# A change to a kernel

A Trainium2 kernel in raw Bass. Each change is traced through the code before it is run; then its result is given, and at the end why.

## The inputs

From the reference program:

~~~python
D_MODEL = 1024
BATCH = 1
SEQ = 512
DEPTH = 1
DEC_BATCH = 8
DEC_SEQ = 1
PAST_LEN = 512
PAGE_SIZE = 128
SSD_HEADS = 16
SSD_HEAD_DIM = 64
SSD_WIDTH = SSD_HEADS * SSD_HEAD_DIM
SSD_GROUPS = 2
SSD_STATE = 128
SSD_CONV = 4
SSD_CONV_DIM = SSD_WIDTH + 2 * SSD_GROUPS * SSD_STATE
SSD_CHUNK = 128
SC_WIDTH = 512
SC_CONV = 3
SB_HEADS = 8
SB_HEAD_DIM = 64
SB_WIDTH = SB_HEADS * SB_HEAD_DIM
SB_BLOCK = 128
SB_BIAS_INIT = -6.0
N_BRANCHES = 3
D_FF = 2816
EPS = 1e-6
IN_SPLITS = (N_BRANCHES * D_MODEL, SSD_WIDTH, SSD_CONV_DIM, SSD_HEADS,
             SC_WIDTH, SC_WIDTH, SC_WIDTH, SB_WIDTH, SB_WIDTH, SB_WIDTH)
IN_COLS = sum(IN_SPLITS)
kernel_name = "hybrid_ssd_shortconv_stickbreaking_macaron_step"
~~~

The reference program's inputs, by name, type and shape:

~~~text
x_prompt: float32 [1, 512, 1024]
x_sample: float32 [8, 1, 1024]
cache_sb_k: float32 [1, 40, 128, 8, 64]
cache_sb_v: float32 [1, 40, 128, 8, 64]
page_table: int32 [8, 4]
state_ssd: float32 [1, 8, 16, 64, 128]
state_ssd_conv: float32 [1, 8, 3, 1536]
state_sc_conv: float32 [1, 8, 2, 512]
ffn1_norm: float32 [1, 1024]
ffn1_w_gate: float32 [1, 1024, 2816]
ffn1_w_up: float32 [1, 1024, 2816]
ffn1_w_down: float32 [1, 2816, 1024]
mix_norm: float32 [1, 1024]
w_in: float32 [1, 1024, 8720]
gate_bias: float32 [1, 3072]
ssd_conv_w: float32 [1, 4, 1536]
ssd_conv_b: float32 [1, 1536]
ssd_dt_bias: float32 [1, 16]
ssd_a_log: float32 [1, 16]
ssd_d: float32 [1, 16]
ssd_norm: float32 [1, 1024]
sc_conv_w: float32 [1, 3, 512]
sb_q_norm: float32 [1, 64]
sb_k_norm: float32 [1, 64]
sb_logit_bias: float32 [1, 8]
w_proj_a: float32 [1, 1024, 1024]
w_proj_b: float32 [1, 512, 1024]
w_proj_c: float32 [1, 512, 1024]
w_out: float32 [1, 1024, 1024]
ffn2_norm: float32 [1, 1024]
ffn2_w_gate: float32 [1, 1024, 2816]
ffn2_w_up: float32 [1, 1024, 2816]
ffn2_w_down: float32 [1, 2816, 1024]
~~~

## The kernel

This version passes the check below. Parts that the changes do not touch are left out, as marked.

~~~python
from contextlib import ExitStack
import concourse.bass as bass
from concourse import mybir
F32 = mybir.dt.float32
F32R = mybir.dt.float32r
I32 = mybir.dt.int32
ALU = mybir.AluOpType
ACT = mybir.ActivationFunctionType
AX_X = mybir.AxisListType.X
ds = bass.ds
P = 128
D = 1024
NP = 512
NS = 8
T = NP + NS
# ... lines 16 to 20 left out
HD = 64
SB_HEADS = 8
SB_T = SB_HEADS * HD // P
PAGES = 4
SSD_HEADS = 16
SSD_T = SSD_HEADS * HD // P
GROUPS = 2
GT = SSD_T // GROUPS
CH = NP // P
XBC_T = SSD_T + 2 * GROUPS
# ... lines 31 to 51 left out
SLOTS = 4
# ... lines 53 to 65 left out
SCORE_AT = [0, 512, 1024, 896]
SCORE_W = [512, 384, 256, 128]
SCORES = 1280
SCORE_PARTS = (slice(640, SCORES), slice(0, 640))
# ... lines 70 to 72 left out
        self.sem, self.n = sem, n
    def now(self, i, k=0):
        return self.n * i + (self.n + k + 1)
    def before(self, i, k=0):
# ... lines 77 to 79 left out
        self.eng, self.sem, self.n, self.step = eng, sem, 0, 0
# ... lines 81 to 89 left out
def build(nc, ins, outs):
    ctx = ExitStack()
    with ctx:
# ... lines 93 to 112 left out
        after = sb("after", [P, P])
# ... lines 114 to 121 left out
        sb_bias = sb("sb_bias", [P, SB_HEADS])
        ssd_cols = sb("ssd_cols", [P, 2, SSD_T])
# ... lines 124 to 126 left out
        table = sb("table", [1, NS * PAGES], I32)
        ps = ctx.enter_context(nc.psum_tensor("ps", [P, 8, 512], F32))
# ... lines 129 to 146 left out
        zs, yb, yc, xb, qdec, dt_t, la_t, end_branch = plan(
            0, ("zs", [P, SSD_T, T], F32), ("yb", [P, SC_T, T], F32), ("yc", [P, SB_T, T], F32),
            ("xb", [P, XBC_T, 3 + T], F32), ("qdec", [P, SB_T, NS], F32), ("dt_t", [SSD_HEADS, T], F32),
            ("la_t", [SSD_HEADS, T], F32))
        ysq, ysum, _ = plan(4 * T * (SSD_T + SB_T + SC_T), ("ysq", [P, 2, T], F32), ("ysum", [P, GROUPS, T], F32))
        qr, kr, vr, qh, kh, v_tok, zb, lg, spl, strict, spl_hi, spl_lo, _ = plan(
            end_branch, ("qr", [P, T], F32), ("kr", [P, T], F32), ("vr", [P, T], F32), ("qh", [P, T], F32),
            ("kh", [P, T], F32), ("v_tok", [P, CH, P], F32), ("zb", [P, 2, SCORES], F32),
            ("lg", [P, 2, SCORES], F32), ("spl", [P, 2, SCORES], F32), ("strict", [P, P], F32),
            ("spl_hi", [P, 2, SCORES], F32R), ("spl_lo", [P, 2, SCORES], F32R))
        pages, q_row, qb, zd, lgd, spd, end_sample = plan(
            end_branch, ("pages", [P, SLOTS, PAGES, 512], F32), ("q_row", [SB_T * NS, P], F32),
            ("qb", [P, SB_T, NS, P], F32), ("zd", [P, PAGES, NS, SB_HEADS], F32),
            ("lgd", [P, PAGES, NS, SB_HEADS], F32), ("spd", [P, PAGES, NS, SB_HEADS], F32))
        expand, own, own_v, token_rows, wd4, at_ = plan(
            end_sample - 4 * 3 * 256 - 4 * NS * 512, ("expand", [SSD_HEADS, SSD_T, P], F32),
            ("own", [P, SB_HEADS, HD], F32), ("own_v", [P, NS // SLOTS, SB_HEADS * HD], F32),
            ("token_rows", [P, SLOTS], F32), ("wd4", [P, PAGES, SLOTS * SB_HEADS], F32))
        assert at_ <= end_sample - 4 * 3 * 256
        (bt, ct, dt_tok, la_tok, cs_tok, to_end, ch_dec, cs_t, sprev, scprev, cdec, ctmp, dtda, dtda_t, xdd, bc_row,
         sel_1, _) = plan(
            end_sample, ("bt", [P, GROUPS, NP], F32), ("ct", [P, GROUPS, NP], F32),
# ... lines 169 to 172 left out
            ("ctmp", [P, XBC_T, NS], F32), ("dtda", [P, SSD_T, 2, NS], F32), ("dtda_t", [SSD_HEADS, 2, NS], F32),
            ("xdd", [P, SSD_T, NS], F32), ("bc_row", [2 * GROUPS * NS, P], F32),
            ("sel_1", [SSD_HEADS, P], F32R))
        (sctail, b_tok, cb, xd, xde, hin, gbuf, csc, state, stmp, outer, bb, cbb, ydec, scx, sel_0, end_ssd) = plan(
            end_branch, ("sctail", [P, SC_T, 2 + NS], F32), ("b_tok", [P, GROUPS, CH, P], F32), ("cb", [P, GROUPS, NP], F32),
            ("xd", [P, 2, CH, P], F32), ("xde", [P, CH, P], F32),
            ("hin", [P, CH + 1, P], F32), ("gbuf", [P, 2, NP], F32), ("csc", [P, 2, NP], F32),
# ... lines 180 to 185 left out
        def x_tile(t):
            return xb[:, t, 0:NP]
        x_kept = nc.dram_tensor("x_kept", (P, DT, T), F32, kind="Internal").ap()
        bc_kept = nc.dram_tensor("bc_kept", (2 * GROUPS * NS, P), F32, kind="Internal").ap()
# ... lines 190 to 242 left out
        w_ready = signal("w_ready", 2)
        pv_done = signal("pv_done", 2)
# ... lines 245 to 259 left out
        wd4_ready = signal("wd4_ready", 1)
# ... lines 261 to 263 left out
        pvd_done = signal("pvd_done", SLOTS)
# ... lines 265 to 292 left out
        hin_ready = signal("hin_ready", 2)
        hfin_written = [sem("hfin_written0"), sem("hfin_written1")]
        sel_ready = signal("sel_ready", 4)
        cs_spread = signal("cs_spread", 4)
        seg_ready = signal("seg_ready", 4)
        decay_ready = signal("decay_ready", 4)
        ecs_ready = signal("ecs_ready", 4)
        csc_ready = signal("csc_ready", 4)
        g_ready = signal("g_ready", 4)
        y_summed = signal("y_summed", 2)
        y_ready = signal("y_ready", 2)
# ... lines 304 to 387 left out
        def branches_stored(eng):
            for written in state_written:
                eng.wait_ge(written, 16 * SC_T)
            eng.wait_ge(hfin_written[0], 16 * SSD_T)
# ... lines 392 to 396 left out
        def _(sp):
# ... lines 398 to 432 left out
            def load_pages(cache, i, b):
                for p in range(PAGES):
                    page = sp.value_load(table[0:1, ds(i * (SLOTS * PAGES) + b * PAGES + p, 1)], min_val=0,
# ... lines 436 to 458 left out
            with sp.Fori(0, NS // SLOTS) as i:
                for b in range(SLOTS):
                    sp.wait_ge(pages_used.sem, pages_used.now(NS // SLOTS - 1, b))
                    sp.wait_ge(pvd_done.sem, pvd_done.before(i, b))
# ... lines 463 to 466 left out
            sp.wait_ge(pvd_done.sem, pvd_done.now(NS // SLOTS - 1, SLOTS - 1))
# ... lines 468 to 475 left out
            def load_bc(g, k):
                rows = bc_kept[(GROUPS * k + g) * NS:(GROUPS * k + g + 1) * NS, :]
                sp.dma_start((bb, cbb)[k][:, :, :].rearrange("p b n -> p (b n)"),
                             rows.rearrange("b n -> (b n)").partition_broadcast(P)).then_inc(bc_landed[k], 16)
# ... lines 480 to 489 left out
            sp.dma_start(outs["ssd_conv_p"], xb[:, :, NP:NP + 3]).then_inc(out_written, 16)
            sp.dma_start(outs["ssd_conv_s"][:, :, 2, :], xb[:, :, 3 + NP:3 + T]).then_inc(out_written, 16)
# ... lines 492 to 494 left out
            for t in range(SSD_T):
# ... lines 496 to 501 left out
                if t < SSD_T - 1:
                    load_state(t + 1)
                sp.wait_ge(hin_ready.sem, hin_ready.now(0, t))
# ... lines 505 to 528 left out
        def _(act):
# ... lines 530 to 546 left out
            def ffn_a(n, u_a, o_a):
                def turn(a, i):
                    for j in range(4):
                        m = j // 2
                        h = 2 * i + (2 * a + m)
                        u, o = u_a + 4 * a + j, o_a + 4 * a + j
                        round_unit(u + 1, 4 * i, DT)
                        if a == 0 and j == 0:
                            inverse_rms(2 * (n - 1))
                            act.preload_act_table(ACT.Silu)
                        wait_output(act, o, 4 * i)
                        if j % 2 == 0:
                            nc.scalar.activation(silu[:, :], silu[:, :], ACT.Silu).then_inc(silu_ready, 1)
                        else:
                            nc.scalar.activation(hid_hi[:, ds(h, 1), :], prod[:, :].unsqueeze(1), ACT.Copy
                                                 ).then_inc(hid_hi_ready, 1)
                turn(0, 0)
                with act.Fori(0, FT // 2 - 1) as i:
                    turn(1, i)
# ... lines 566 to 582 left out
            with act.Fori(0, SB_T) as t:
                link.loop(t, 2 + 2 * 2 * 2)
                up = 8 * t
                def rms_inverse(k, dst):
                    act.wait_ge(qk_summed.sem, qk_summed.now(t, k))
                    link(nc.scalar.activation(halves(dst), ps[:, 4 + 2 * k:6 + 2 * k, 0:HALF], ACT.Ln,
                                              bias=eps[:, 0:1], scale=1.0 / HD))
                    nc.scalar.activation(dst, dst, ACT.Exp, scale=-0.5).then_inc(qk_root.sem, 1)
                def softplus_log(e):
                    for n, part in enumerate(SCORE_PARTS):
                        act.wait_ge(z_biased.sem, z_biased.now(t, 2 * e + n))
                        link(nc.scalar.activation(lg[:, e, part], zb[:, e, part], ACT.Abs))
# ... lines 595 to 602 left out
                def weights(e):
                    act.wait_ge(tail_taken.sem, tail_taken.now(t, e))
                    nc.scalar.activation(zb[:, e, :], zb[:, e, :], ACT.Exp).then_inc(w_exped.sem, 1)
# ... lines 606 to 645 left out
            nc.scalar.activation(dtda_t[:, 1, :], la_t[:, NP:T], ACT.Exp).then_inc(prep_a, 1)
# ... lines 647 to 684 left out
            def decays(t, e):
# ... lines 686 to 690 left out
                last.then_inc(seg_ready.sem, 1)
                nc.scalar.activation(csc[:, e, :], ps[:, (6, 4)[e], :], ACT.Exp).then_inc(ecs_ready.sem, 1)
                act.wait_ge(seg_ready.sem, seg_ready.now(0, h))
                nc.scalar.activation(gbuf[:, e, :], gbuf[:, e, :], ACT.Exp, scale=-1.0).then_inc(decay_ready.sem, 1)
            with act.Fori(0, NS // SLOTS) as i:
                def silu_x(b):
                    act.wait_ge(conv_ready.sem, conv_ready.now(i, b))
                    nc.scalar.activation(xb[:, ds(SLOTS * i + b, 1), 0:NP], (sq, sumsq)[b % 2][:, 0:NP].unsqueeze(1),
# ... lines 699 to 708 left out
            def square_y(t):
                act.wait_ge(y_ready.sem, y_ready.now(0, t))
# ... lines 711 to 714 left out
            act.wait_ge(pvd_done.sem, pvd_done.now(NS // SLOTS - 1, SLOTS - 1))
# ... lines 716 to 718 left out
            for t in range(SSD_T):
# ... lines 720 to 722 left out
                if t < SSD_T - 1:
# ... lines 724 to 737 left out
                if t % 2:
                    for n in squares_of(t):
                        if n < SSD_T - 1:
# ... lines 741 to 747 left out
            square_y(SSD_T - 1)
# ... lines 749 to 785 left out
        def _(dve):
# ... lines 787 to 792 left out
            nc.vector.memset(blocks[0:HD, 0:HD], 1.0)
            nc.vector.memset(blocks[HD:P, HD:P], 1.0).then_inc(consts_set, 1)
# ... lines 795 to 804 left out
            def ffn_a(n, u_a, o_a):
                def turn(a, i):
                    for j in range(4):
                        m = j // 2
                        h = 2 * i + (2 * a + m)
                        u, o = u_a + 4 * a + j, o_a + 4 * a + j
                        rest_unit(u + 1, 4 * i, DT)
                        if a == 0 and j == 0:
                            dve.wait_ge(rstd_ready, 2 * n - 1)
                        if j % 2 == 0:
                            wait_unit(dve, u, 4 * i)
                            scaled(halves(silu[:, :]), o).then_inc(acc_read, 1)
                        else:
                            dve.wait_ge(silu_ready, h + (1 + (n - 1) * FT))
                            link(nc.vector.tensor_tensor(silu[:, :], silu[:, :], rstd[:, :], ALU.mult))
                            wait_unit(dve, u, 4 * i)
                            nc.vector.tensor_tensor(halves(prod[:, :]), acc(o), halves(silu[:, :]), ALU.mult
                                                    ).then_inc(acc_read, 1)
                            dve.wait_ge(hid_hi_ready, h + (1 + (n - 1) * FT))
                            nc.vector.tensor_tensor(hid_lo[:, ds(h, 1), :], prod[:, :].unsqueeze(1),
                                                    hid_hi[:, ds(h, 1), :].bitcast(F32), ALU.subtract
                                                    ).then_inc(hid_ready, 1)
                turn(0, 0)
                with dve.Fori(0, FT // 2 - 1) as i:
                    link.loop(i, 2)
                    turn(1, i)
# ... lines 831 to 855 left out
            link(nc.vector.tensor_scalar(qk_g[:, 0:1], qk_g[:, 0:1], HD ** -0.5, None, ALU.mult))
# ... lines 857 to 862 left out
            with dve.Fori(0, SB_T) as t:
# ... lines 864 to 873 left out
                def bias_z(e):
                    dve.wait_ge(scored.sem, scored.now(t, e))
                    for part in SCORE_PARTS:
                        nc.vector.tensor_scalar(zb[:, e, part], flat[:, 2048 + part.start:2048 + part.stop],
# ... lines 878 to 885 left out
                def softplus(e):
                    for n, part in enumerate(SCORE_PARTS):
                        dve.wait_ge(log_ready.sem, log_ready.now(t, 2 * e + n))
                        link(nc.vector.scalar_tensor_tensor(spl[:, e, part], zb[:, e, part], 0.0, lg[:, e, part],
# ... lines 890 to 895 left out
                    link(nc.vector.scalar_tensor_tensor(zb[:, e, :], zb[:, e, :], 0.0, lg[:, e, :], ALU.min,
                                                        ALU.subtract))
                def take_tail(e):
                    dve.wait_ge(tail_summed.sem, tail_summed.now(t, e))
                    nc.vector.tensor_tensor(zb[:, e, :], zb[:, e, :], flat[:, 2048:2048 + SCORES], ALU.subtract
                                            ).then_inc(tail_taken.sem, 1)
                def mask_weights(e):
                    dve.wait_ge(w_exped.sem, w_exped.now(t, e))
                    mask_diagonal(zb[:, e, :], 0)
                    mask_diagonal(zb[:, e, :], 1).then_inc(w_ready.sem, 1)
# ... lines 906 to 914 left out
                link(nc.vector.tensor_copy(qdec[:, ds(t, 1), :], qh[:, NP:T].unsqueeze(1)))
# ... lines 916 to 923 left out
                nc.vector.tensor_copy(v_tok[:, :, :], ps[:, 7, :].rearrange("p (c d) -> p c d", c=CH)
# ... lines 925 to 943 left out
                dve.wait_ge(pv_done.sem, pv_done.now(t, 1))
                nc.vector.tensor_copy(yc[:, ds(t, 1), 0:NP], ps[:, 7:8, :]).then_inc(yc_ready.sem, 1)
# ... lines 946 to 952 left out
            def conv(dst, t):
                link(nc.vector.tensor_scalar(dst, xb[:, t, 0:NP], conv_w[:, 0, t:t + 1], conv_w[:, 4, t:t + 1],
                                             ALU.mult, ALU.add))
                for k in range(1, 4):
                    last = nc.vector.scalar_tensor_tensor(dst, xb[:, t, k:k + NP], conv_w[:, k, t:t + 1], dst,
# ... lines 958 to 975 left out
            nc.vector.tensor_copy(dtda_t[:, 0, :], dt_t[:, NP:T])
# ... lines 977 to 980 left out
            for k in range(GROUPS):
                conv(bt[:, k, :], SSD_T + k).then_inc(bc_conved, 1)
# ... lines 983 to 985 left out
            with dve.Fori(0, NS // SLOTS) as i:
                for b in range(SLOTS):
                    pass_gate(G_PRE + b, SLOTS * i)
                    dve.wait_ge(kq_ready.sem, kq_ready.now(i, b))
                    nc.vector.tensor_reduce(zd[:, :, ds(SLOTS * i + b, 1), :].rearrange("p g o h -> p (g o) h"),
                                            pages[:, b, :, :].rearrange("p g (h d) -> p g h d", d=HD), AX_X, ALU.add
                                            ).then_inc(pages_used.sem, 1)
            dve.wait_ge(pages_used.sem, pages_used.now(NS // SLOTS - 1, SLOTS - 1))
            nc.vector.tensor_tensor(zd[:, :, :, :].rearrange("p g b h -> p (g b) h"),
                                    zd[:, :, :, :].rearrange("p g b h -> p (g b) h"),
                                    sb_bias[:, :].unsqueeze(1).broadcast_to([P, PAGES * NS, SB_HEADS]), ALU.add
# ... lines 997 to 1011 left out
            conv(ct[:, 0, :], SSD_T + GROUPS).then_inc(bc_conved, 1)
            take_gate(U_GATE + G0_PREP, O_GATE + G0_PREP, G0_PREP)
            dve.wait_ge(taild_ready, 1)
            nc.vector.tensor_tensor(zd[:, :, :, :], zd[:, :, :, :],
                                    ps[:, 6, 0:PAGES * NS * SB_HEADS].rearrange("p (g b h) -> p g b h", g=PAGES, b=NS),
                                    ALU.subtract).then_inc(wd_raw, 1)
            rest_unit(U_GATE + G0_PREP + 2, 0, DT)
            conv(ct[:, 1, :], SSD_T + GROUPS + 1).then_inc(bc_conved, 1)
            take_gate(U_GATE + G0_PREP + 1, O_GATE + G0_PREP + 1, G0_PREP + 1)
            dve.wait_ge(prep_p, 3)
            link(nc.vector.tensor_copy(cs_t[:, 0:NP], ps[0:R, 4, :]))
            link(nc.vector.tensor_copy(cs_hi[:, 0:NP], cs_t[:, 0:NP]))
            nc.vector.tensor_tensor(cs_lo[:, 0:NP], cs_t[:, 0:NP], cs_hi[:, 0:NP].bitcast(F32), ALU.subtract
                                    ).then_inc(prep_d, 1)
            nc.vector.tensor_copy(dtda[:, :, :, :], ps[:, 5, 0:SSD_T * 2 * NS].rearrange(
                "p (t k b) -> p t k b", t=SSD_T, k=2)).then_inc(prep_d, 1)
            dve.wait_ge(cdec_ready, 1)
            dve.wait_ge(prep_d, 7)
            nc.vector.tensor_tensor(xdd[:, :, :], cdec[:, 0:SSD_T, :], dtda[:, :, 0, :], ALU.mult).then_inc(xdd_ready, 1)
            dve.wait_ge(bc_turned, 1)
            nc.vector.tensor_copy(bc_row[:, :], ps[0:2 * GROUPS * NS, 6, 0:P]).then_inc(bc_row_ready, 1)
            with dve.Fori(0, NS // SLOTS) as i:
                link.loop(i, 3 * SLOTS)
                dve.wait_ge(wd_ready, 1)
                nc.vector.tensor_copy(wd4[:, :, :].rearrange("p g (b h) -> p g b h", b=SLOTS),
                                      zd[:, :, ds(SLOTS * i, SLOTS), :]).then_inc(wd4_ready.sem, 1)
                for b in range(SLOTS):
# ... lines 1039 to 1041 left out
                    conved = (sq, sumsq)[b % 2][:, 0:NP].unsqueeze(1)
# ... lines 1043 to 1046 left out
                    link(nc.vector.tensor_scalar(conved, xb[:, t, 0:NP], conv_w[:, 0, t], conv_w[:, 4, t], ALU.mult,
                                                 ALU.add))
                    for k in range(1, 4):
                        tap_ = nc.vector.scalar_tensor_tensor(conved, xb[:, t, k:k + NP], conv_w[:, k, t], conved,
# ... lines 1051 to 1056 left out
                dve.wait_ge(pvd_done.sem, pvd_done.now(i, SLOTS - 1))
# ... lines 1058 to 1062 left out
            dve.wait_ge(pvd_done.sem, pvd_done.now(NS // SLOTS - 1, SLOTS - 1))
# ... lines 1064 to 1076 left out
            nc.vector.tensor_copy(yc[:, :, NP:T].rearrange("p t (i b) -> p t i b", i=NS // SLOTS),
# ... lines 1078 to 1081 left out
            dve.wait_ge(zs_ready, SSD_T)
# ... lines 1083 to 1085 left out
            def tile_xd(t):
                dve.wait_ge(xs_turned.sem, xs_turned.now(0, t))
                nc.vector.tensor_tensor(xd[:, t % 2, :, :].rearrange("p c (h d) -> p c h d", h=2),
                                        ps[:, 4, :].rearrange("p (c h d) -> p c h d", c=CH, h=2),
                                        dt_tok[:, :, 2 * t:2 * t + 2].unsqueeze(3).broadcast_to([P, CH, 2, HD]),
                                        ALU.mult).then_inc(xd_ready.sem, 1)
            def tile_states(t):
# ... lines 1093 to 1096 left out
                for c in range(1, CH):
                    link(last)
                    for e in range(2):
                        cols = slice(HD * e, HD * e + HD)
                        last = nc.vector.scalar_tensor_tensor(
                            hin[:, c + 1, cols], hin[:, c, cols], ch_dec[:, c, 2 * t + e:2 * t + e + 1],
                            ps[:, 5, P * c + HD * e:P * c + HD * e + HD], ALU.mult, ALU.add)
                last.then_inc(hin_ready.sem, 1)
            def head_g(t, e):
                dve.wait_ge(decay_ready.sem, decay_ready.now(0, 2 * t + e))
                nc.vector.tensor_tensor(gbuf[:, e, :], gbuf[:, e, :], cb[:, t // GT, :], ALU.mult
                                        ).then_inc(g_ready.sem, 1)
            def tile_y(t):
# ... lines 1110 to 1112 left out
                nc.vector.tensor_tensor(zs[:, t, 0:NP], zs[:, t, 0:NP], x_t, ALU.mult).then_inc(y_ready.sem, 1)
            def sample_y(t):
# ... lines 1115 to 1118 left out
                nc.vector.tensor_tensor(zs[:, t, NP:T], zs[:, t, NP:T], ydec[:, :], ALU.mult
# ... lines 1120 to 1133 left out
            def sc_conv(it):
                nc.vector.tensor_copy(sctail[:, it, :], scx[:, NP:2 + T]).then_inc(sc_tail_copied, 1)
                link(nc.vector.tensor_scalar(prod[:, 0:NP], scx[:, 0:NP], sc_w[:, 0, it:it + 1], None, ALU.mult))
                for n in range(1, 3):
                    link(nc.vector.scalar_tensor_tensor(prod[:, 0:NP], scx[:, n:n + NP], sc_w[:, n, it:it + 1],
                                                        prod[:, 0:NP], ALU.mult, ALU.add))
                link(nc.vector.tensor_scalar(prod[:, NP:T], scx[:, 2 + NP:2 + T], sc_w[:, 2, it:it + 1], None,
                                             ALU.mult))
                for n in range(2):
                    link(nc.vector.scalar_tensor_tensor(prod[:, NP:T], scprev[:, it, n, :],
                                                        sc_w[:, n, it:it + 1], prod[:, NP:T], ALU.mult, ALU.add))
                link(nc.vector.tensor_tensor(prod[:, :], prod[:, :], rstd[:, :], ALU.mult))
            for t in range(SSD_T):
# ... lines 1147 to 1168 left out
            tile_y(SSD_T - 1)
# ... lines 1170 to 1177 left out
            sample_y(SSD_T - 1)
# ... lines 1179 to 1230 left out
        def _(pool):
# ... lines 1232 to 1265 left out
            for src, k in ((sprev[:, :, 1, :], 1), (sprev[:, :, 2, :], 2), (xb[:, :, 3 + NP:3 + T], 3)):
# ... lines 1267 to 1270 left out
            with pool.Fori(0, NS // SLOTS) as i:
                for b in range(SLOTS):
# ... lines 1273 to 1275 left out
                    nc.gpsimd.tensor_tensor(tiles, tiles, query.unsqueeze(1).broadcast_to([P, PAGES, SB_T, P]),
# ... lines 1277 to 1280 left out
            link(nc.gpsimd.affine_select(out=e2, in_=e2, compare_op=ALU.is_ge, fill=0.0, base=0,
                                         pattern=[[1, SSD_T * P]], channel_multiplier=-HD))
            nc.gpsimd.affine_select(out=e2, in_=e2, compare_op=ALU.is_ge, fill=0.0, base=HD - 1,
                                    pattern=[[-1, SSD_T * P]], channel_multiplier=HD).then_inc(expand_set, 1)
            link(nc.gpsimd.memset(own[:, :, :], 0.0))
            link(nc.gpsimd.memset(token_rows[:, :], 0.0))
            for b in range(SLOTS):
                rows = slice(32 * b, 32 * b + 32)
                nc.gpsimd.affine_select(out=own[rows, :, :], in_=own[rows, :, :], compare_op=ALU.not_equal, fill=1.0,
                                        base=-SB_HEADS * b, pattern=[[-1, SB_HEADS], [0, HD]], channel_multiplier=1)
                last = nc.gpsimd.memset(token_rows[rows, b:b + 1], 1.0)
# ... lines 1292 to 1302 left out
            pool.wait_ge(pvd_done.sem, pvd_done.now(NS // SLOTS - 1, SLOTS - 1))
# ... lines 1304 to 1318 left out
            for t in range(SSD_T):
                pool.wait_ge(xd_ready.sem, xd_ready.now(0, t))
                pool.wait_ge(states_ready.sem, states_ready.now(0, t - 1))
                nc.gpsimd.tensor_tensor(xde[:, :, :].rearrange("p c (h d) -> p c h d", h=2),
                                        xd[:, t % 2, :, :].rearrange("p c (h d) -> p c h d", h=2),
                                        to_end[:, :, 2 * t:2 * t + 2].unsqueeze(3).broadcast_to([P, CH, 2, HD]),
                                        ALU.mult).then_inc(xde_ready.sem, 1)
                for e in range(2):
                    pool.wait_ge(ecs_ready.sem, ecs_ready.now(0, 2 * t + e))
                    nc.gpsimd.tensor_tensor(csc[:, e, :], csc[:, e, :], ct[:, t // GT, :], ALU.mult
                                            ).then_inc(csc_ready.sem, 1)
# ... lines 1330 to 1342 left out
                if t == SSD_T - 1:
# ... lines 1344 to 1347 left out
            def load_back(n):
                c = n // 2 if n < 2 * DT else n - 2 * DT
                g = (1 + n % 2) * DT + c if n < 2 * DT else c
                slot = n % GATE_SLOTS
                if n >= GATE_SLOTS:
                    wait_output(pool, O_MERGE + n - GATE_SLOTS)
                pool.dma_start(gates[:, slot, :], gates_kept[:, g, :]).then_inc(gate_landed[slot], 16)
            assert GATE_SLOTS <= SC_T
            pool.wait_ge(y_split, 1)
            gates_stored(pool, GATES - G_POST)
            for n in range(GATE_SLOTS):
                load_back(n)
            gates_stored(pool, GATES)
            for n in range(GATE_SLOTS, GATES):
                load_back(n)
            pool.wait_ge(y_split, 4)
            add_squares(2)
        @block.tensor
        def _(pe):
            def stats(n):
                pe.wait_ge(sumsq_ready, DT * (n + 1))
                for h in range(2):
                    mm = nc.tensor.matmul(ps[:, 4 + h, 0:HALF], ones[:, :], sumsq[:, h * HALF:(h + 1) * HALF],
                                          start=True, stop=True)
                mm.then_inc(stats_ready, 1)
            def ffn(n, u_a, o_a, u_b, o_b):
                for j in range(4):
                    multiply_unit(u_a + j, 0, o_a + j, 0, DT, xg,
                                  ready=(lambda k: (xg_ready, 2 * (n - 1) * DT + k + 1)) if j == 0 else None)
                    if j == 0:
                        stats(2 * (n - 1))
                with pe.Fori(0, FT // 2 - 1) as i:
                    for j in range(4):
                        multiply_unit(u_a + 4 + j, 4 * i, o_a + 4 + j, 4 * i, DT, xg)
                with pe.Fori(0, 2) as i:
                    for j in range(12):
                        k0, kt = DOWN_K[j % 3]
                        multiply_unit(u_b + j, 12 * i, o_b + j // 3, 4 * i, kt,
                                      lambda k: (hid_hi[:, k0 + k, :], hid_lo[:, k0 + k, :]), j % 3 == 0, j % 3 == 2,
                                      ready=(lambda k: (hid_ready, (n - 1) * FT + k0 + k + 1)) if j < 3 else None)
            pe.wait_ge(consts_set, CONSTS)
            pe.wait_ge(sums_rounded, 2)
            ffn(1, U_FFN1A, O_FFN1A, U_FFN1B, O_FFN1B)
            multiply_unit(U_DT, 0, O_DT, 0, DT, xg, ready=lambda k: (xg_ready, DT + k + 1))
            stats(1)
            with pe.Fori(0, SB_T) as t:
                def unit(j, begin=0, end=DT):
                    multiply_unit(U_ATT + j, 8 * t, O_ATT + j, 8 * t, DT, xg, span=(begin, end))
                def head_sums(k, src):
                    pe.wait_ge(qk_squared.sem, qk_squared.now(t, k))
                    if k == 0:
                        pe.wait_ge(tail_taken.sem, tail_taken.before(t, 1))
                    else:
                        pe.wait_ge(yc_ready.sem, yc_ready.before(t))
                    for h in range(2):
                        mm = nc.tensor.matmul(ps[:, 4 + 2 * k + h, 0:HALF], blocks[:, :],
                                              src[:, h * HALF:(h + 1) * HALF], start=True, stop=True)
                    mm.then_inc(qk_summed.sem, 1)
                def scores(e):
                    pe.wait_ge(qk_normed.sem, qk_normed.now(t, 1))
                    if e:
                        pe.wait_ge(tail_taken.sem, tail_taken.now(t, 0))
                    rows = slice(HD * e, HD * e + HD)
                    for j in range(CH):
                        mm = nc.tensor.matmul(flat[:, 2048 + SCORE_AT[j]:2048 + SCORE_AT[j] + SCORE_W[j]],
                                              kh[rows, P * j:P * j + P], qh[rows, P * j:NP], start=True, stop=True)
                    mm.then_inc(scored.sem, 1)
                def tails(e):
                    for j in reversed(range(CH)):
                        if j in (3, 1):
                            pe.wait_ge(sp_ready.sem, sp_ready.now(t, 2 * e + (j == 1)))
                        at = SCORE_AT[j]
                        for n, part in enumerate((spl_hi, spl_lo)):
                            mm = nc.tensor.matmul(flat[:, 2048 + at:2048 + at + SCORE_W[j]], after_r[:, :],
                                                  part[:, e, at:at + SCORE_W[j]], start=n == 0,
                                                  stop=j == CH - 1 and n == 1)
                        for later in range(j + 1, CH):
                            skip = P * (later - j)
                            for n, part in enumerate((spl_hi, spl_lo)):
                                mm = nc.tensor.matmul(flat[:, 2048 + at + skip:2048 + at + SCORE_W[j]], ones_r[:, :],
# ... lines 1428 to 1442 stand in the diff
                unit(2)
                head_sums(1, prod)
                unit(3)
                scores(0)
                unit(4)
                wait_output(pe, O_ATT + 2, 8 * t)
                pe.wait_ge(qk_root.sem, qk_root.now(t, 1))
                for c in range(CH):
                    mm = nc.tensor.transpose(ps[:, 7, P * c:P * c + P], vr[:, P * c:P * c + P], ident[:, :])
                mm.then_inc(v_turned.sem, 1)
                unit(5, end=4)
                tails(0)
# ... lines 1455 to 1465 stand in the diff
                                ).then_inc(q_turned, 1)
            for g in range(G_PRE):
                gate(g)
            with pe.Fori(0, NS // SLOTS) as i:
                for b in range(SLOTS):
                    gate(G_PRE + b, SLOTS * i)
            R = SSD_HEADS
            pe.wait_ge(prep_d, 3)
            for c in range(CH):
                for bank, src in ((4, dt_t), (5, la_t)):
                    mm = nc.tensor.transpose(ps[:, bank, R * c:R * c + R], src[:, P * c:P * c + P], ident[0:R, 0:R])
            mm.then_inc(prep_p, 1)
            gate(G0_PREP)
            pe.wait_ge(prep_d, 4)
            lt = la_tok[:, :, :].rearrange("p c h -> p (c h)")
            nc.tensor.matmul(ps[:, 4, 0:CH * R], upto[:, :], lt, start=True, stop=True)
            nc.tensor.matmul(ps[:, 7, 0:CH * R], ones[:, :], lt, start=True, stop=True).then_inc(prep_p, 1)
            pe.wait_ge(spd_ready, 1)
            W8 = NS * SB_HEADS
            for g in range(PAGES):
                for later in range(g, PAGES):
                    mm = nc.tensor.matmul(ps[:, 6, W8 * g:W8 * g + W8], (after if later == g else ones)[:, :],
                                          spd[:, later, :, :].rearrange("p b h -> p (b h)"), start=later == g,
                                          stop=later == PAGES - 1)
            mm.then_inc(taild_ready, 1)
            gate(G0_PREP + 1)
            pe.wait_ge(cdec_ready, 1)
            pe.wait_ge(wd_raw, 1)
            nc.tensor.transpose(ps[0:2 * GROUPS * NS, 6, 0:P], cdec[:, SSD_T:XBC_T, :].rearrange("p t b -> p (t b)"),
                                ident[:, :]).then_inc(bc_turned, 1)
            pe.wait_ge(prep_d, 5)
            for c in range(CH):
                nc.tensor.transpose(ps[0:R, 4, P * c:P * c + P], cs_tok[:, c, :], ident[:, :])
            pe.wait_ge(expand_set, 1)
            pe.wait_ge(prep_a, 4)
            for t in range(SSD_T):
                mm = nc.tensor.matmul(ps[:, 5, 2 * NS * t:2 * NS * t + 2 * NS], expand[:, t, :],
                                      dtda_t[:, :, :].rearrange("p k b -> p (k b)"), start=True, stop=True)
            mm.then_inc(prep_p, 1)
            pe.wait_ge(wd_ready, 1)
            pe.wait_ge(prep_a, 6)
# ... lines 1507 to 1519 stand in the diff
            for g in range(GROUPS):
                for c in range(CH):
                    mm = nc.tensor.transpose(ps[:, 4 + g, P * c:P * c + P], bt[:, g, P * c:P * c + P], ident[:, :])
                mm.then_inc(b_turned, 1)
            def score_bc(g):
                for c in range(CH):
                    cols = slice(P * c, P * c + P)
                    mm = nc.tensor.matmul(ps[:, 6 + g, cols], bt[:, g, cols], ct[:, g, cols], start=True, stop=True)
                mm.then_inc(cb_made, 1)
            score_bc(0)
            pe.wait_ge(own_v_ready, NS // SLOTS)
            score_bc(1)
            pe.wait_ge(b_tok_ready, GROUPS)
            for i in range(NS // SLOTS):
                for t in range(SB_T):
                    mm = nc.tensor.matmul(ps[:, 5, SLOTS * (SB_T * i + t):SLOTS * (SB_T * i + t + 1)],
                                          own_v[:, i, P * t:P * t + P], token_rows[:, :], start=True, stop=True)
            mm.then_inc(v_summed, 1)
            pe.wait_ge(cb_ready, GROUPS)
            def spread(t, e):
                pe.wait_ge(sel_ready.sem, sel_ready.now(0, 2 * t + e))
                for n, part in enumerate((cs_hi, cs_lo)):
                    mm = nc.tensor.matmul(ps[:, (6, 4)[e], :], heads_sel[e][:, :], part[:, 0:NP], start=n == 0,
                                          stop=n == 1)
                mm.then_inc(cs_spread.sem, 1)
# ... lines 1545 to 1552 stand in the diff
            turn(0)
            spread(0, 0)
            for t in range(SSD_T):
                u, o = U_SSD + 3 * (t // 2), O_SSD + 3 * (t // 2)
                j = t % 2
                multiply_unit(u + j, 0, o + j, 0, DT, xg, span=(0, 2))
                pe.wait_ge(xd_ready.sem, xd_ready.now(0, t))
                spread(t, 1)
                pe.wait_ge(xde_ready.sem, xde_ready.now(0, t))
                pe.wait_ge(hin_ready.sem, hin_ready.now(0, t - 1))
                if t == 0:
                    pe.wait_ge(yc_sampled, 1)
                for c in range(CH):
                    mm = nc.tensor.matmul(ps[:, 5, P * c:P * c + P], b_tok[:, t // GT, c, :], xde[:, c, :], start=True,
                                          stop=True)
                mm.then_inc(states_ready.sem, 1)
# ... lines 1569 to 1589 stand in the diff
            pe.wait_ge(ysum_ready, SSD_T)
            for g in range(GROUPS):
                for h in range(2):
                    mm = nc.tensor.matmul(ps[:, 4 + 2 * g + h, 0:HALF], ones[:, :],
                                          ysum[:, g, h * HALF:(h + 1) * HALF], start=True, stop=True)
                mm.then_inc(ysum_spread, 1)
            with pe.Fori(0, DT // 2) as i:
                for c in range(2):
                    u, o = U_MERGE + c, O_MERGE + 2 * c
                    r = u % SPLITS
                    pe.wait_ge(unit_split, STAGES + u + 1 + 2 * i)
                    for n in range(2):
                        pe.wait_ge(y_split, n + 1)
                        pe.wait_ge(acc_read, o + n + 1 + 4 * i)
                        for k in range(4):
                            for m, (wt, v) in enumerate(((w_hi, y_hi), (w_hi, y_lo), (w_lo, y_hi))):
                                for h in range(2):
                                    mm = nc.tensor.matmul(acc(o + n)[:, h, :], wt[:, r, 4 * n + k, :],
                                                          v[:, 8 + 4 * n + k, h * HALF:(h + 1) * HALF],
                                                          start=k == 0 and m == 0, stop=k == 3 and m == 2)
                        mm.then_inc((b_done, unit_done)[n], 1)
            with pe.Fori(0, DT // 2) as i:
                for c in range(2):
                    multiply_unit(U_MERGE_A + c, 2 * i, O_MERGE_A + c, 2 * i, DT,
                                  lambda k: (y_hi[:, k, :], y_lo[:, k, :]), ready=lambda k: (y_split, 3 + k // GT))
            with pe.Fori(0, 2) as i:
                for j in range(4):
                    multiply_unit(U_OUT + j, 4 * i, O_OUT + j, 4 * i, DT, lambda k: (m_hi[:, k, :], m_lo[:, k, :]),
                                  ready=(lambda k: (m_ready, k + 1)) if j == 0 else None)
            ffn(2, U_FFN2A, O_FFN2A, U_FFN2B, O_FFN2B)
def kernel(**inputs):
    import numpy as np
    import concourse.bacc as bacc
    from concourse.bass_utils import run_bass_kernel_spmd as run
    a = {k: np.asarray(v) for k, v in inputs.items()}
    def cols(v):
        return v.reshape(-1, P).T
    def flat(parts):
        return np.ascontiguousarray(np.stack(parts, 1))
    tok = np.concatenate([a["x_prompt"].reshape(-1, D), a["x_sample"].reshape(-1, D)], 0)
    laid = {
        "x_t": np.ascontiguousarray(tok.T.reshape(DT, P, T).transpose(1, 0, 2)),
        "norms": flat([cols(a["ffn1_norm"]), cols(a["mix_norm"]), cols(a["ffn2_norm"])]),
        "gate_b": np.ascontiguousarray(cols(a["gate_bias"])),
        "conv_w": flat([cols(a["ssd_conv_w"][0, k]) for k in range(4)] + [cols(a["ssd_conv_b"])]),
        "sc_w": flat([cols(a["sc_conv_w"][0, k]) for k in range(3)]),
        "qk_g": np.ascontiguousarray(np.stack([np.tile(a["sb_q_norm"][0], 2), np.tile(a["sb_k_norm"][0], 2)], 1)),
        "ssd_cols": flat([cols(np.repeat(a["ssd_d"][0], HD)), cols(a["ssd_norm"])]),
        "ssd_rows": np.ascontiguousarray(np.stack([a["ssd_dt_bias"][0], a["ssd_a_log"][0]], 1)),
        "table": a["page_table"].reshape(1, -1),
        "sb_bias": a["sb_logit_bias"].reshape(-1),
        "ssd_prev": np.ascontiguousarray(a["state_ssd_conv"][0].reshape(NS, 3, XBC_T, P).transpose(3, 2, 1, 0)),
        "sc_prev": np.ascontiguousarray(a["state_sc_conv"][0].reshape(NS, 2, SC_T, P).transpose(3, 2, 1, 0)),
    }
    laid["w_proj_bc"] = np.concatenate([a["w_proj_b"], a["w_proj_c"]], 1)
    for name in ("cache_sb_k", "cache_sb_v", "state_ssd", "ffn1_w_gate", "ffn1_w_up", "ffn1_w_down", "w_in",
                 "w_proj_a", "w_out", "ffn2_w_gate", "ffn2_w_up", "ffn2_w_down"):
        laid[name] = a[name]
    shapes = {"y_t": (P, DT, T), "k_t": (P, SB_T, T), "v_t": (P, SB_T, T), "ssd_p": (P, SSD_T * P),
              "ssd_s": (1, NS, SSD_HEADS, HD, P), "ssd_conv_p": (P, XBC_T, 3), "ssd_conv_s": (P, XBC_T, 3, NS),
              "sc_conv_p": (P, SC_T, 2), "sc_conv_s": (P, SC_T, 2, NS)}
    nc = bacc.Bacc("TRN2", target_bir_lowering=False, num_devices=1)
    ins = {k: nc.dram_tensor("in_" + k, v.shape, mybir.dt.from_np(v.dtype), kind="ExternalInput").ap()
           for k, v in laid.items()}
    outs = {k: nc.dram_tensor("out_" + k, s, F32, kind="ExternalOutput").ap() for k, s in shapes.items()}
    build(nc, ins, outs)
    r = run(nc, [{"in_" + k: v for k, v in laid.items()}], core_ids=[0]).results[0]
    def tokens(name):
        v = r["out_" + name].transpose(2, 1, 0).reshape(T, -1)
        return v[:NP], v[NP:]
    (yp, ys), (kp, ks), (vp, vs) = tokens("y_t"), tokens("k_t"), tokens("v_t")
    return (yp.reshape(1, NP, D), ys.reshape(NS, 1, D),
            kp.reshape(1, 1, NP, SB_HEADS, HD), vp.reshape(1, 1, NP, SB_HEADS, HD),
            ks.reshape(1, NS, 1, SB_HEADS, HD), vs.reshape(1, NS, 1, SB_HEADS, HD),
            r["out_ssd_p"].T.reshape(1, 1, SSD_HEADS, HD, P), r["out_ssd_s"],
            r["out_ssd_conv_p"].transpose(2, 1, 0).reshape(1, 1, 3, XBC_T * P),
            r["out_ssd_conv_s"].transpose(3, 2, 1, 0).reshape(1, NS, 3, XBC_T * P),
            r["out_sc_conv_p"].transpose(2, 1, 0).reshape(1, 1, 2, SC_T * P),
            r["out_sc_conv_s"].transpose(3, 2, 1, 0).reshape(1, NS, 2, SC_T * P))
~~~

## The check

Each version is built for the chip and then run in the instruction-level simulator with its race detector on. The run must end, and the outputs must be finite and agree with the reference within bounds. A version can fail by a data race, a semaphore race, a deadlock, NaN or inf, wrong values, a read of memory that it has not written, or a refusal by the build. The simulator fills memory that was never written with NaN and refuses most reads of bytes that still belong to an earlier tile. The race detector takes semaphore waits and drains, with what follows from them, as order. Queue order serves between TensorE's matmuls and transposes, except in the row-tile case below; on another engine it does not order a compute instruction's write after an earlier compute instruction's read, whatever the distance. It also counts as data races, when nothing orders them, two engines on one PSUM bank and 32-partition quadrant, reads included; two matmuls from different row tiles of one tiling mode into one bank and quadrant; and two Pool instructions in which different Q7 cores both read or both write the same 16 partitions, the cores being counted from each operand's start partition. A wait on an engine's compute instruction covers its earlier compute instructions. Most reads of SBUF or PSUM bytes last written under another tensor's name are refused, padding included.

## Change 1, to the kernel above

~~~diff
--- before.py
+++ after.py
@@ -1428,15 +1428,17 @@
                                                       part[:, e, SCORE_AT[later]:SCORE_AT[later] + SCORE_W[later]],
                                                       start=False, stop=later == CH - 1 and n == 1)
                     mm.then_inc(tail_summed.sem, 1)
-                def values(e):
-                    pe.wait_ge(w_ready.sem, w_ready.now(t, e))
+                def values():
                     pe.wait_ge(v_tok_ready.sem, v_tok_ready.now(t))
-                    cols = slice(HD * e, HD * e + HD)
+                    pe.wait_ge(w_ready.sem, w_ready.now(t, 1))
                     for j in range(CH):
-                        mm = nc.tensor.matmul(ps[cols, 7, P * j:NP], v_tok[:, j, cols],
-                                              zb[:, e, SCORE_AT[j]:SCORE_AT[j] + SCORE_W[j]],
-                                              start=j == 0, stop=j == CH - 1)
-                    mm.then_inc(pv_done.sem, 1)
+                        for e in range(2):
+                            cols = slice(HD * e, HD * e + HD)
+                            mm = nc.tensor.matmul(ps[cols, 7, P * j:NP], v_tok[:, j, cols],
+                                                  zb[:, e, SCORE_AT[j]:SCORE_AT[j] + SCORE_W[j]],
+                                                  start=j == 0, stop=j == CH - 1)
+                            if j == CH - 1:
+                                mm.then_inc(pv_done.sem, 1)
                 unit(0)
                 unit(1)
                 head_sums(0, sq)
@@ -1455,11 +1457,10 @@
                 unit(5, begin=4)
                 scores(1)
                 unit(6)
-                values(0)
                 unit(7, end=2)
                 tails(1)
                 unit(7, begin=2)
-                values(1)
+                values()
             def gate(g, step=0, first=(U_GATE, O_GATE)):
                 multiply_unit(first[0] + g, step, first[1] + g, step, DT, xg)
             nc.tensor.transpose(ps[0:SB_T * NS, 4, 0:P], qdec[:, :, :].rearrange("p t b -> p (t b)"), ident[:, :]
@@ -1507,13 +1508,16 @@
             with pe.Fori(0, NS // SLOTS) as i:
                 for b in range(SLOTS):
                     gate(G0_V + b, SLOTS * i)
+                pe.wait_ge(wd4_ready.sem, wd4_ready.now(i))
+                for b in range(SLOTS):
                     pe.wait_ge(page_landed[b], 64 * i + 64 * (NS // SLOTS + 1))
-                    pe.wait_ge(wd4_ready.sem, wd4_ready.now(i))
-                    rows = slice(4 * SB_HEADS * b, 4 * SB_HEADS * (b + 1))
-                    for g in range(PAGES):
+                for g in range(PAGES):
+                    for b in range(SLOTS):
+                        rows = slice(4 * SB_HEADS * b, 4 * SB_HEADS * (b + 1))
                         mm = nc.tensor.matmul(ps[rows, 7, :], wd4[:, g, :],
                                               pages[:, b, g, :], start=g == 0, stop=g == PAGES - 1)
-                    mm.then_inc(pvd_done.sem, 1)
+                        if g == PAGES - 1:
+                            mm.then_inc(pvd_done.sem, 1)
             pe.wait_ge(bc_silued, 4)
             pe.wait_ge(prep_d, 7)
             pe.wait_ge(bc_row_ready, 1)
@@ -1545,8 +1549,8 @@
             def turn(t):
                 pe.wait_ge(xs_ready.sem, xs_ready.now(t // SLOTS, t % SLOTS))
                 if t:
-                    pe.wait_ge(g_ready.sem, g_ready.now(0, 2 * t - 1))
-                    pe.wait_ge(csc_ready.sem, csc_ready.now(0, 2 * t - 1))
+                    pe.wait_ge(seg_ready.sem, seg_ready.now(0, 2 * t - 1))
+                    pe.wait_ge(ecs_ready.sem, ecs_ready.now(0, 2 * t - 1))
                 for c in range(CH):
                     mm = nc.tensor.transpose(ps[:, 4, P * c:P * c + P], x_tile(t)[:, P * c:P * c + P], ident[:, :])
                 mm.then_inc(xs_turned.sem, 1)
@@ -1569,21 +1573,23 @@
                 multiply_unit(u + j, 0, o + j, 0, DT, xg, span=(2, DT))
                 if t % 2:
                     multiply_unit(u + 2, 0, o + 2, 0, DT, xg)
+                if t < SSD_T - 1:
+                    turn(t + 1)
+                    spread(t + 1, 0)
                 for e in range(2):
                     pe.wait_ge(g_ready.sem, g_ready.now(0, 2 * t + e))
                     pe.wait_ge(csc_ready.sem, csc_ready.now(0, 2 * t + e))
-                    if e == 0:
-                        pe.wait_ge(hin_ready.sem, hin_ready.now(0, t))
-                        pe.wait_ge(y_ready.sem, y_ready.now(0, t - 1))
-                    rows = slice(HD * e, HD * e + HD)
-                    for c in range(CH):
-                        cols = slice(P * c, P * c + P)
+                pe.wait_ge(hin_ready.sem, hin_ready.now(0, t))
+                pe.wait_ge(y_ready.sem, y_ready.now(0, t - 1))
+                for c in range(CH):
+                    cols = slice(P * c, P * c + P)
+                    for e in range(2):
+                        rows = slice(HD * e, HD * e + HD)
                         nc.tensor.matmul(ps[rows, 7, cols], xd[:, t % 2, c, rows], gbuf[:, e, cols], start=True, stop=False)
+                    for e in range(2):
+                        rows = slice(HD * e, HD * e + HD)
                         mm = nc.tensor.matmul(ps[rows, 7, cols], hin[:, c, rows], csc[:, e, cols], start=False,
                                               stop=True)
-                    if e == 0 and t < SSD_T - 1:
-                        turn(t + 1)
-                        spread(t + 1, 0)
                 mm.then_inc(y_summed.sem, 1)
             for g in range(GATES - G_POST, GATES):
                 gate(g, first=(U_POST - (GATES - G_POST), O_POST - (GATES - G_POST)))
~~~

### Trace

1. The diff, in order.
   - Hunk 1: `values(e)` becomes one `values()`. It waits for `w_ready.now(t, 1)` and alternates e inside j. It touches bank 7, `v_tok`, `zb` and `pv_done`.
   - Hunk 2: `values(0)` goes from between unit(6) and unit(7). One call stands at the end.
   - Hunk 3: each decode trip runs its four gates first, then waits for `wd4_ready` and all four `page_landed`, then runs g outside b. It touches bank 7, `wd4`, `pages` and `pvd_done`.
   - Hunk 4: `turn(t)` waits for `seg_ready` and `ecs_ready` instead of `g_ready` and `csc_ready`. It touches bank 4.
   - Hunk 5: `turn(t + 1)` and `spread(t + 1, 0)` move ahead of all y matmuls of tile t, and e alternates inside c. It touches banks 4, 6 and 7, `xd`, `gbuf`, `csc` and `hin`.

2. Hunk 1, accumulation: can two open groups in bank 7 clear each other? e=0 writes partitions 0-63 (quadrants 0 and 1) and e=1 writes 64-127 (quadrants 2 and 3). The Trainium skill's PSUM page makes the zero region a bank times the written quadrants, so the starts are independent. At j=0 each start covers columns 0:512. j=1 adds at 128:512, j=2 at 256:512 and j=3 at 384:512. Score widths 512, 384, 256 and 128 match these outputs. Both operands keep 128 contraction rows, so no row-tile pair arises. The sums hold.

3. Hunk 1, order: is the dropped wait for `w_ready.now(t, 0)` needed? With n=2, the thresholds at t=0 are 3 and 4, at t=1 they are 5 and 6, and at t=3 they are 9 and 10. The increments come from `mask_weights` on one engine, and waiting for the second covers the first. `pv_done` rises twice at j=3, in e order, and each increment follows that head's final read. The printed reader of these sums in bank 7, `yc`, waits for `pv_done.now(t, 1)`.

4. Hunk 2: could delaying head 0 stop head 1 or spoil bank 7? `scores(1)` spans flat columns 2048 to 3327, which are banks 4, 5 and half of 6. `tails(1)` uses the same span. Neither writes bank 7. `head_sums(1)` of the next trip does write bank 7 and waits for `yc_ready.before(t)`, which follows the copy after `pv_done`. `tails(1)` needs `sp_ready`, produced by softplus of head 1, whose printed path goes through `scored` and `log_ready`, without `pv_done`. Some of the vector loop is left out, but no printed line closes a cycle.

5. Hunk 3, first trip: `page_landed[b]` is awaited at 64 * 0 + 64 * 3 = 192, so two key rounds of 64 plus one value round. The second trip waits for 256. Can the round for 256 arrive before the wait for 192? SP waits for `pvd_done.before(1, b)` before loading that slot, and that count is reached only after slot b's g=3 matmul. That matmul stands behind the wait for 192, so each slot's two rounds stay separate.

6. Hunk 3, `pvd_done`: at n=4, trip 0 signals levels 5 to 8 and trip 1 levels 9 to 12. Increments occur at g=3 for b=0, 1, 2, 3, so slot b's level still means that all four pages of that slot were read. Rows 0:32, 32:64, 64:96 and 96:128 are separate quadrants, and four interleaved groups keep separate written-bits. `wd4[:, g, :]` has 4 * 8 = 32 columns, matching 32 output rows.

7. Hunk 3, reuse and progress: on trip 1, who protects bank 7 and `wd4`? The vector engine waits for `pvd_done.now(i, SLOTS - 1)` at the end of its trip before moving on, and the next `wd4` copy increments `wd4_ready` later in its stream. PE waits for that before writing. In trip 0, SP's `before(0, b)` levels are 1 to 4, the initial range of a signal, so loads need no matmul of this loop. The gates precede the pages; the vector engine's printed conv lines hold no wait for `pvd_done` before its trip end. No cycle shows.

8. Hunk 4: is bank 4 free when `turn(t)` transposes into it? Its earlier contents are `spread(t - 1, 1)`. ACT reads that bank for the segment differences, ending at `seg_ready`, and for `csc[:, e, :]` by Exp, ending at `ecs_ready`. `now(0, 2 * t - 1)` names head 1 of the previous tile. The later multiply steps on the vector and Pool engines work on SBUF only. The bank itself is therefore released by the new waits.

9. Hunk 5, `xd`: `tile_xd(t + 1)` overwrites slot (t + 1) % 2, last read by y of t - 1. It waits for `xs_turned` of t + 1, which is issued after those y matmuls, and matmuls complete in program order. At t=1, slot 0 held tile 0, whose y matmuls are earlier in the PE stream. The slot being read for tile t is the other one. This closes.

10. Hunk 5, bank 6: `spread(t + 1, 0)` overwrites the sums ACT read for tile t, head 0. `turn(t + 1)` just before it waits for `ecs_ready.now(0, 2 * t + 1)`, and ACT's level for head 1 comes after head 0. Bank 7 is guarded by `y_ready.now(0, t - 1)`, and each c finishes its start=False adds before the next c starts in the same quadrants. These close too.

11. Hunk 5, `gbuf` and `csc`: these have two slots, indexed by e, not by tile. What keeps ACT from refilling slot 0 for t + 1 while PE reads it for t? In the old order, the e=0 matmuls of t came first, then `turn(t + 1)`, then `spread(t + 1, 0)` with its `cs_spread` increment. ACT needs the spread sums before `decays(t + 1, 0)`, so `cs_spread` also told it that slot 0 had been read.

12. In the new order at t=0, PE issues `turn(1)`, `spread(1, 0)` and its `cs_spread` increment at level 4 + 3 = 7. Only then does it wait for `g_ready` and `csc_ready` levels 5 and 6, then read `gbuf[:, 0, cols]` and `csc[:, 0, cols]`. ACT can see level 7 and run `nc.scalar.activation(csc[:, e, :], ps[:, (6, 4)[e], :], ACT.Exp)` with e=0 for tile 1. Nothing printed makes this write wait for those reads. The same holds for the segment values in `gbuf[:, 0, :]`, and for t=3 (spread of tile 4) and t=6 (spread of tile 7); t=7 issues no next spread.

13. Could another chain order it? `sel_ready` for 2t + 2 precedes the spread, and `xs_ready` comes from earlier work. PE's own `g_ready` waits stand after the spread. For head 1, `spread(t + 1, 1)` still comes after y of t, so slot 1 stays covered. The opening of `decays` and ACT's caller lines are left out; a `y_summed` or `y_ready` wait there would order slot 0. The printed lines show none, and the old order needed none.

14. Weighing: hunks 1 to 4 and the flags hold. The moved spread removes the release of head 0's slot, so the fault expected first is ACT overwriting `csc[:, 0, :]` or `gbuf[:, 0, :]` with PE's reads unordered. Overwritten values could also spoil y, but the missing order itself is what the detector meets. The forecast is a data race.

Verdict before the run: it fails with a data race (chance of passing: 12 in 100).

### Result

The version failed with a data race.

~~~text
RaceCondition: Single-core race (core 0)
WRITE(gbuf_113) without proper synchronization with prior op READ(gbuf_113) which is PE instruction #6225, but this WRITE is only synchronized with PE instructions through #6224.
Prior Instruction I-7703 :  PE Matmult wait:S[y_ready]>=2 out=[dt.float32@ps_set+3584:[[4096, 64], [1, 128]]] in=[dt.float32@gbuf_113_set:[[1024, 128], [1, 128]], dt.float32@xd_110_set:[[1024, 128], [1, 64]]] start_tensor_calc=True stop_tensor_calc=False tile_size=(128, 64) tile_position=(0, 0) 
Current Instruction I-2321 : ACT Activation wait:S[cs_spread]>=7 out=[dt.float32@gbuf_113_set:[[1024, 128], [1, 128]]] in=[dt.float32@ps_set+3072:[[4096, 128], [1, 128]], dt.float32@cs_tok_94_set+2:[[64, 128], [1, 1]], -1, 0] func=ActivationFunctionType.Relu 
~~~

## Trying a fix

Step 12 found this fault: ACT waits only for `cs_spread` level 7, then overwrites `gbuf` slot 0, which PE #6225 reads behind `y_ready` level 2. This repair makes ACT's head-0 writes wait for the previous tile's `y_summed`. One wait in `decays` covers `csc` too.

~~~diff
--- before.py
+++ after.py
@@ -684,4 +684,6 @@
                                      ).then_inc(sel_ready.sem, 1)
             def decays(t, e):
+                if t and e == 0:
+                    act.wait_ge(y_summed.sem, y_summed.now(0, t - 1))
                 h = 2 * t + e
                 act.wait_ge(cs_spread.sem, cs_spread.now(0, h))
~~~

`y_summed.now(0, t - 1)` follows every read of both slots by tile t - 1, so the `gbuf` and `csc` rewrites are ordered; slot 1 already has `spread(t, 1)` behind them. The count is 3 for tile 1, one rise per tile. The main risk is a cycle, yet the old `spread(t + 1, 0)` already stood behind the same inputs of y. A second race hidden by left-out lines is possible but less likely than a pass. Chance of passing: 86 in 100.

The patched version passed the check.

The pass confirms that the race on `gbuf` slot 0 is gone and that the added wait makes no cycle; the patched version was not run on a chip. It cures the fault with real order, and the same wait stands before the `csc` write. The early `turn` and `spread` stay, but ACT can no longer fill slot 0 for the next tile during the y matmuls. Further slots for `gbuf` and `csc`, if space allows, are another place to mend, so a wait for `y_summed` is one repair and not the only one.

## Why change 1 failed

A slot may be refilled only by a write ordered after its last read. Before the change the head-0 matmuls stood ahead of `spread(t + 1, 0)` in the PE stream, so its increment also reported slot 0 as read.

A chip is exposed too: the Trainium skill's architecture page says that engines run in parallel and synchronize only through semaphores, and that unsynced access to one memory is a real hazard. Corrupted values there are likely on some timing, but neither version was run on a chip.

The trace in hindsight. The forecast was right. Steps 11 and 12 decided it: the slots go by head, and the spread's increment was raised ahead of the reads.

Steps 12 and 13 rested on the left-out opening of `decays`; the failing run settles that no wait there orders the `gbuf` write. The race on `csc` that step 14 names beside it stays likely, as the message does not name that pair. The patched version passed, so in it the detector met no fault in the hunks that steps 2 to 10 cleared, though no run tested any hunk alone.

To carry over. When a step whose semaphore starts another engine's refill is moved ahead of reads of the buffer, check whether that semaphore was also the only signal that the slot had been read.
